# A change to a kernel

A Trainium2 kernel in raw Bass. Each change is traced through the code before it is run; then its result is given, and at the end why.

## The inputs

From the reference program:

~~~python
D_MODEL = 1024
BATCH = 1
SEQ = 256
DEPTH = 1
N_MIXERS = 2
EPS = 1e-6
ATT_Q_HEADS = 16
ATT_KV_HEADS = 4
ATT_GROUP = ATT_Q_HEADS // ATT_KV_HEADS
ATT_HEAD_DIM = 64
WINDOW = 128
ATT_BLOCK = 128
REL_BUCKETS = 32
REL_MAX_DIST = 128
RET_HEADS = 4
RET_QK_DIM = D_MODEL // RET_HEADS
RET_V_DIM = 2 * RET_QK_DIM
RET_CHUNK = 128
ROPE_BASE = 10000.0
FFN_HIDDEN = -(-8 * D_MODEL // (3 * 256)) * 256
DEPTH_2 = 2
GRID_W = 64
CTX_LEN = 256
LN_EPS = 1e-5
HEAD_DIM = 64
N_HEADS_A = D_MODEL // (2 * HEAD_DIM)
V_DIM = 2 * HEAD_DIM
QK_W = N_HEADS_A * 2 * HEAD_DIM
V_W = N_HEADS_A * V_DIM
ATTN_OUT = V_W
ATTN_SCALE = HEAD_DIM ** -0.5
Q_BLOCK = 128
ROPE_AXIS_PAIRS = HEAD_DIM // 4
CHUNK = 128
SGU_GROUPS = 4
SGU_W = D_MODEL // 2
SGU_GC = SGU_W // SGU_GROUPS
AB_IN = 2 * QK_W + V_W + 2 * SGU_W
AB_OUT = ATTN_OUT + SGU_W
AB_SPLITS = [QK_W, 2 * QK_W, 2 * QK_W + V_W, 2 * QK_W + V_W + SGU_W]
POOL_WINDOWS = (2, 4, 8, 16)
N_POOL_GROUPS = len(POOL_WINDOWS)
P_HEADS = 8
def setup_inputs(seed=0):
    out = dict(first_inputs(seed))
    for name, value in second_inputs(seed + 1).items():
        if name != "x":
            out[name + "_2"] = value
    return out
def setup_inputs(seed=0):
    import zlib
    import numpy as np
    out = dict(_drawn_inputs(seed))
    spreads = {}
    factors = {'att_sink': 64.0,
     'mix_norm_pre': 3.535,
     'mix_norm_post': 2.702,
     'ffn_norm_post': 3.246,
     'ada_b_2': 2.995,
     'diff_lam_2': 5.476,
     'diff_norm_g_2': 23.652,
     'sgu_ln_g_2': 22.225,
     'sgu_ln_b_2': 45.488,
     'sgu_b_2': 7.431,
     'pool_scale_2': 4.878}
    for name, (base, spread) in spreads.items():
        noise = np.random.default_rng([zlib.crc32(name.encode()), seed]).standard_normal(out[name].shape)
        drawn = base * np.exp(spread * noise) if base else spread * noise
        out[name] = __import__('jax').numpy.asarray(drawn.astype(out[name].dtype))
    for name, factor in factors.items():
        out[name] = (out[name] * factor).astype(out[name].dtype)
    return out
~~~

## The kernel

This version passes the check below. Parts that the changes do not touch are left out, as marked.

~~~python
from contextlib import ExitStack
import numpy as np
import concourse.bass as bass
from concourse import mybir
F32 = mybir.dt.float32
F32R = mybir.dt.float32r
U32 = mybir.dt.uint32
I32 = mybir.dt.int32
ALU = mybir.AluOpType
ACT = mybir.ActivationFunctionType
X = mybir.AxisListType.X
D = 1024
EPS = 1e-6
LN_EPS = 1e-5
ALPHA = 4.0 ** 0.25
# ... lines 16 to 21 stand in the diff
class Once:
    def __init__(self, e):
        self.e, self.seen = e, {}
    def wait_ge(self, sem, value):
        if self.seen.get(id(sem), 0) < value:
            self.e.wait_ge(sem, value)
            self.seen[id(sem)] = value
def vada(m):
    return m + 1 + min(max(m - 23, 0), 8)
def make_plan():
    plan = []
    P = lambda *t: plan.append(t)
    turn = [0]
    def bank(rot):
        turn[0] += 1
        return rot[turn[0] % len(rot)]
    def ada(*ms):
# ... lines 39 to 136 stand in the diff
    five = (0, 1, 2, 6, 7)
    at = {0: [43], 1: [44], 2: [45], 3: [46], 4: [47], 6: [48, 49], 7: [50], 8: [51, 52], 9: [53], 10: [54],
          11: [55], 13: [56, 57], 14: [58, 59]}
    ctx = iter(range(8))
    rope, pend = 0, None
    for i in range(16):
        n = IN + i
        P("ldw", n + 2)
        if i < 15:
# ... lines 146 to 152 stand in the diff
            if i == 12:
                P("mod", 7, 3, 0)
# ... lines 155 to 157 left out
        b = bank(five)
# ... lines 159 to 169 left out
    at = {5: 60, 6: 61, 7: 62, 8: 63, 10: 64, 11: 65, 12: 66, 13: 67, 14: 68, 15: 69, 16: 70}
    for n in range(19):
        if n < 16:
            P("ds", n)
        if 0 <= n - 1 < 16:
            P("dn", n - 1)
# ... lines 176 to 187 stand in the diff
            P("mod", 8, 5, 0)
        if 0 <= n - 2 < 16:
            P("dt", n - 2)
        if 0 <= n - 3:
            P("do", n - 3)
            if (n - 3) % 8 == 7:
# ... lines 194 to 200 stand in the diff
        n = AO + i
        if n + 2 < END:
            P("ldw", n + 2)
        if i == 0:
            ada(71)
# ... lines 206 to 221 left out
    def keys_part(ly, s4):
# ... lines 223 to 225 left out
        def chunk(i, lo, hi):
            b = bank(high)
            if hi - lo == 256:
                for k in (0, 4):
                    P("pq", ly, s4, i, lo, hi, k, k + 4, b)
                    yield
            else:
                P("pq", ly, s4, i, lo, hi, 0, 8, b)
            P("pqe", ly, s4, i, lo, hi, b)
            yield
# ... lines 236 to 379 left out
        own = (k, ring == "g")
# ... lines 381 to 384 left out
class Count:
    def __init__(self):
        self.n = 0
# ... lines 388 to 394 stand in the diff
        self.at, count = {}, {}
        self.bank, self.ev, self.rs, self.rn = {}, {}, {}, {}
        self.tt_p, self.tt_a, self.tt_v = {}, {}, {}
        self.last_pq, self.pq_of, self.pqe_for, self.rope_part = {}, {}, {}, {}
        ev = rs = rn = tp = ta = tv = pq = 0
        for kind, *a in plan:
# ... lines 401 to 437 left out
            if kind == "pqe":
                ly, s4, i, lo, hi, b = a
# ... lines 440 to 449 left out
def build(nc, I, out):
    ctx = ExitStack()
    with ctx:
        BASE = 16512
        plan = make_plan()
        nth = Places(plan)
        where = tenants(plan)
        def at(name, kb, shape, dt=F32):
            return nc.alloc_sbuf_tensor_at(name, shape, dt, offset=BASE + int(kb * 1024))
# ... lines 459 to 465 left out
        def sem(name):
            return ctx.enter_context(nc.semaphore(name))
        XS = at("XS", 0, [128, 2, D])
        H = at("H", 8, [128, 2, D])
        R = [at(f"R{i}", 16 + 4 * i, [128, D]) for i in range(6)]
        CP = at("CP", 40, [128, 912])
        ident, cosT, sinT = CP[:, 0:128], CP[:, 128:384], CP[:, 384:640]
        rotM, iota, flip = CP[:, 640:768], CP[:, 768:784], CP[:, 784:912]
        ACC = at("ACC", 44, [128, 2048])
        junk = at("junk", 60, [128, 1024])[:, :]
        XH, XL = at("XH", 64, [128, 8, 256], F32R), at("XL", 72, [128, 8, 256], F32R)
        WH = [at(f"WH{i}", 104 + 16 * i, [128, 2048], F32R) for i in range(2)]
        WL = [at(f"WL{i}", 112 + 16 * i, [128, 2048], F32R) for i in range(2)]
        XT = at("XT", 204, [128, 3, 256])
        QT, KT, VV = at("QT", 136, [128, 8, 256]), at("KT", 144, [128, 2, 256]), at("VV", 146, [128, 2, 256])
        BE = at("BE", 148, [128, 16, 384])
# ... lines 482 to 487 stand in the diff
        ACX = at("ACX", 190, [128, 2048])
        CH, CL = at("CH", 136, [128, 8, 256], F32R), at("CL", 144, [128, 8, 256], F32R)
# ... lines 490 to 509 left out
        SM = at("SM", 200, [128, 3, 128])
        ones, one8 = sb("ones", [128, 128]), sb("one8", [128, 8])
        zero8, gn8 = sb("zero8", [128, 8]), sb("gn8", [128, 8])
        C1, C2, C3 = sb("C1", [128, 128]), sb("C2", [128, 128]), sb("C3", [128, 128])
        CS = sb("CS", [128, 24])
        MC = [sb(f"MC{i}", [128, 48]) for i in range(3)]
# ... lines 516 to 521 left out
        SK = sb("SK", [128, 16])
# ... lines 523 to 529 left out
        lam = st[:, 16:17]
        PS = ctx.enter_context(nc.psum_tensor("PS", [128, 8, 512], F32))
# ... lines 532 to 553 left out
        def chunk(x, i, t):
            return x[:, i, t * 128:(t + 1) * 128]
        def heads(ap):
            return ap.rearrange("p (a b) -> p a b", a=8)
        units = [(s2, i, t) for s2 in range(2) for i in range(4) for t in range(2)]
        order = [(t, hd) for t in range(2) for hd in range(8)]
        d_cp, d_x, d_sm, d_sm2, d_tab, d_sk, d_td, d_be = (sem("d_" + n) for n in (
            "cp", "x", "sm", "sm2", "tab", "sk", "td", "be"))
        d_ctx, d_lam, d_gn, d_r5, d_r1, d_k, d_out = (sem("d_" + n) for n in (
# ... lines 563 to 576 stand in the diff
         v_hsq, v_hn, v_fold, v_sc, v_rb, v_rn, v_tt, v_r7, v_sub, v_ei, v_gt, v_h, v_x, v_cols, v_dot) = (
             sem("v_" + n) for n in (
                 "own", "small", "ms", "rs", "nm", "ada", "mod", "lo", "g", "xtm", "xtl", "sk", "bias", "as", "am",
                 "ad", "an", "ao", "gc", "nb", "add", "ff", "ffl", "s12", "rp", "rope", "lam", "gn", "gm", "gvn",
# ... lines 581 to 608 left out
        XTS = [(H, XH, XL, G1c, MC[0]), (H, XH, XL, G2c, MC[0][:, 24:32]), (XS, XH, XL, G1c, MC[1]),
               (H, CH, CL, G1c[:, 8:16], MX), (H, XH, XL, gn8, zero8)]
        def xuse(i, c):
# ... lines 612 to 618 stand in the diff
                return I["k_ffi"][n - FI]
            if n < IN:
                return I["ffn_w_out"][0][256 * (n - FO):256 * (n - FO) + 256, :].rearrange("(k p) n -> p k n", p=128)
            if n < AO:
                return I["k_win"][WIN_ORDER[n - IN]]
# ... lines 624 to 637 left out
        def _(e):
            w = Once(e)
            for kind, *a in plan:
# ... lines 641 to 680 left out
                elif kind == "ldctx":
                    w.wait_ge(v_add, 4)
                    e.dma_start(H[:, :, :], I["ctx_2"].rearrange("b (t p) d -> p (b t) d", p=128)).then_inc(d_ctx, 16)
                elif kind == "lam":
                    w.wait_ge(v_add, 4)
# ... lines 686 to 692 stand in the diff
                    e.dma_start(wsT, I["k_sguT"].rearrange("g q p -> q g p")).then_inc(d_gn, 16)
# ... lines 694 to 720 left out
        def _(e):
            w = Once(e)
            for kind, *a in plan:
                if kind == "init":
# ... lines 725 to 736 left out
                    e.dma_start(tabk[:, :], I["k_tab"]).then_inc(d_tab, 16)
                    e.dma_start(relb[:, :], I["rel_bias"]).then_inc(d_tab, 16)
                    e.dma_start(SK[:, :], spread(I["att_sink"][0:1, :])).then_inc(d_sk, 16)
                elif kind == "bias":
                    w.wait_ge(v_bias, 1)
# ... lines 742 to 755 stand in the diff
                    e.tensor_scalar(gn8[:, :], zero8[:, :], GN[:, 0:1], None, ALU.add).then_inc(g_gn8, 1)
                elif kind == "ga":
# ... lines 758 to 760 left out
                    w.wait_ge(v_ei, nth("rt", ly, t, j // 16, 5))
# ... lines 762 to 768 left out
        def _(e):
            w = Once(e)
            def act(o, i, f, **kw):
                return e.activation(o, i, f, **kw)
# ... lines 773 to 775 left out
            for kind, *a in plan:
# ... lines 777 to 800 left out
                elif kind == "split":
                    n = a[0]
                    d, arrived, count = slot("ldw", n)
                    for i in range(2):
                        z = slice(1024 * i, 1024 * i + 1024)
                        w.wait_ge(arrived, count)
                        if n >= 2:
                            w.wait_ge(p_part, n - 1)
                        act(WH[n % 2][:, z], d[:, z], ACT.Copy).then_inc(a_hi, 1)
                elif kind == "xt":
                    i, c, b = a
                    src, dh, dl, scale, bias = XTS[i]
# ... lines 813 to 819 stand in the diff
                            w.wait_ge(v_g, 1 if i == 0 else 2) if i < 2 else w.wait_ge(v_s12, i - 1)
                        if u >= 3:
                            w.wait_ge(v_xtl, u - 2)
                        act(z, PS[:, b, 0:256], ACT.Identity, scale=scale[:, c:c + 1],
                            bias=bias[:, c:c + 1]).then_inc(a_xtm, 1)
# ... lines 825 to 829 left out
                    if i == 4:
                        w.wait_ge(p_part, AO)
                    act(dh[:, c, :], z, ACT.Copy).then_inc(a_xth, 1)
                elif kind == "evac":
# ... lines 834 to 848 stand in the diff
                        z = SIL[g % 3]
                        if half == 0:
                            if g >= 3:
                                w.wait_ge(v_ffl, g - 2)
                            w.wait_ge(v_ao, 16)
# ... lines 854 to 880 left out
                elif kind == "as":
                    n = a[0]
                    P, z = Pb[n % 4], ZB[:, n % 4, :]
                    w.wait_ge(v_am, n + 1)
                    for j in range(2):
# ... lines 886 to 904 stand in the diff
                    if r < 2:
# ... lines 906 to 918 left out
                    act(heads(via), col.unsqueeze(2).to_broadcast([128, 8, 128]), ACT.Identity,
                        bias=ones[:, 0:1] if plus else 0.0).then_inc(a_rv, 1)
# ... lines 921 to 996 left out
                elif kind == "pqe":
                    ly, s4, i, lo, hi, b = a
# ... lines 999 to 1018 left out
                elif kind == "pie":
                    t, s2, b = a
# ... lines 1021 to 1032 left out
        def _(e):
            w = Once(e)
            own = Count()
            def rstd(z, n, eps, place):
                e.tensor_scalar(z, z, 1.0 / n, eps, ALU.mult, ALU.add).then_inc(v_ms, 1)
                w.wait_ge(a_rt, place)
                e.reciprocal(z, z).then_inc(v_rs, 1)
                w.wait_ge(v_rs, place)
            def res_norm(name, t, y, row):
                n = nth.rn[name]
# ... lines 1043 to 1049 stand in the diff
                e.bn_stats(bs[:, t, 0, :], XS[:, t, 0:512])
                e.bn_stats(bs[:, t, 1, :], XS[:, t, 512:1024]).then_inc(v_own, 1)
# ... lines 1052 to 1065 left out
            def low(dl, z, dh, u):
                w.wait_ge(a_xth, u + 1)
                e.tensor_tensor(dl, z, dh.bitcast(F32), ALU.subtract).then_inc(v_xtl, 1)
            for kind, *a in plan:
                if kind == "init":
                    w.wait_ge(p_small, 1)
# ... lines 1072 to 1086 stand in the diff
                    if r == 0:
# ... lines 1088 to 1109 left out
                elif kind == "ada":
                    m = a[0]
                    d, arrived, count = slot("lda", m)
                    both = 24 <= m < 32
                    w.wait_ge(arrived, count)
                    w.wait_ge(a_cs, 1)
                    for x in range(2 if both else 1):
                        dst, col = (ACX, 16) if x else (ACC, 0 if m < 24 else 8)
                        sc = CS[:, col + m % 8:col + m % 8 + 1]
                        if m % 8 == 0:
# ... lines 1120 to 1126 stand in the diff
                            e.scalar_tensor_tensor(out=dst[:, :], in0=d[:, :], scalar=sc, in1=dst[:, :], op0=ALU.mult,
                                                   op1=ALU.add).then_inc(v_ada, 1)
                elif kind == "mod":
# ... lines 1130 to 1135 left out
                    bias = (C1 if i < 3 else C2)[:, o:o + 16]
# ... lines 1137 to 1154 left out
                elif kind == "s12":
                    w.wait_ge(v_mod, 5)
                    e.tensor_scalar(G1c[:, 0:8], MC[1][:, 8:16], 1.0, None, ALU.add).then_inc(v_s12, 1)
                    e.tensor_scalar(G1c[:, 8:16], MX[:, 8:16], 1.0, None, ALU.add).then_inc(v_s12, 1)
                elif kind == "xt":
                    i, c, b = a
# ... lines 1161 to 1167 stand in the diff
                            w.wait_ge(v_g, i + 1)
                        else:
# ... lines 1170 to 1177 stand in the diff
                        low(dl[:, c, :], XT[:, u % 3, :], dh[:, c, :], u)
                elif kind == "evac":
                    n = a[0]
                    if FI <= n < FO and (n - FI) % 2:
                        g = (n - FI) // 2
# ... lines 1183 to 1188 left out
                        w.wait_ge(a_ff, g + 1)
                        e.tensor_tensor(GL[:, 2 * g:2 * g + 2, :].rearrange("p a b -> p (a b)"), z[:, :], h.bitcast(F32),
                                        ALU.subtract).then_inc(v_ffl, 1)
# ... lines 1192 to 1209 stand in the diff
                    n = a[0]
                    z = ZB[:, n % 4, :]
                    w.wait_ge(a_as, n + 1)
                    e.tensor_tensor(z[:, 8:10], z[:, 4:6], z[:, 6:8], ALU.add).then_inc(v_own, 1)
                    w.wait_ge(v_own, own.up())
                    e.reciprocal(z[:, 10:12], z[:, 8:10]).then_inc(v_an, 1)
                elif kind == "ao":
# ... lines 1217 to 1224 stand in the diff
                    w.wait_ge(v_mod, 3)
                    e.tensor_tensor(MC[0][:, 40:48], MC[0][:, 40:48], C1[:, 96:104], ALU.mult).then_inc(v_gc, 1)
                elif kind == "addn":
# ... lines 1228 to 1234 stand in the diff
                        w.wait_ge(v_nb, 2 * r + t + 1)
                        e.tensor_tensor(XS[:, t, :], XS[:, t, :], H[:, t, :], ALU.add).then_inc(v_add, 1)
                elif kind == "lam":
# ... lines 1238 to 1336 left out
                elif kind == "fold":
                    ly = a[0]
# ... lines 1339 to 1345 stand in the diff
                    w.wait_ge(d_r5, 16 * (2 * ly + 1))
                    e.tensor_tensor(R[2][:, :], R[2][:, :], R[5][:, :], ALU.mult).then_inc(v_fold, 1)
# ... lines 1348 to 1382 left out
                elif kind in ("tt", "bte"):
                    t = a[1] if kind == "tt" else a[0]
                    for half in range(2) if kind == "tt" else (a[1],):
                        if not nth.on_dve(kind, t, half):
                            continue
                        if kind == "tt":
                            w.wait_ge(p_tt, nth.tt_p["tt", *a, half])
                            scale, bias = G2c2[:, 0:8], G2c2[:, 8:16]
# ... lines 1391 to 1515 left out
        def _(e):
            w = Once(e)
            free = {b: [] for b in range(8)}
            def take(b):
                for s, n in free[b]:
                    w.wait_ge(s, n)
            def mm3(o, lh, ll, rh, rl, first, last):
# ... lines 1523 to 1541 stand in the diff
                    p = mm3(PS[:, b, t * 256:(t + 1) * 256], chunk(xh, k, t), chunk(xl, k, t), h[:, z], l[:, z], k == 0,
                            k == 7)
                return p
            def out_part(n, i, nk, x):
                h, l = WH[n % 2], WL[n % 2]
                steps = [(k, t) for k in range(2) for t in range(2)]
                if 2 * i + 2 == nk:
                    steps.sort(key=lambda s: s[1])
                for s, (k, t) in enumerate(steps):
                    kk = 2 * i + k
                    xh, xl = x(kk, t)
                    w.wait_ge(a_hi, 2 * n + k + 1)
                    w.wait_ge(v_lo, 2 * n + k + 1)
                    for j in range(2):
                        b = 4 + 2 * t + j
                        z = slice(k * 1024 + j * 512, k * 1024 + j * 512 + 512)
                        if kk == 0:
                            take(b)
                        p = mm3(PS[:, b, :], xh, xl, h[:, z], l[:, z], kk == 0, kk == nk - 1)
                    if 2 * i + 2 == nk and s == 1:
                        p.then_inc(p_y, 1)
                return p
            def both(xh, xl):
                return lambda i, t: (chunk(xh, i, t), chunk(xl, i, t))
            def xin(i, t):
                return both(XH, XL)(i, t) if i < 8 else both(GSH, GSL)(i - 8, t)
            for kind, *a in plan:
                if kind == "init":
                    w.wait_ge(d_sm, 128)
                    w.wait_ge(d_cp, 16)
                    e.transpose(PS[:, 0, 0:128], SM[:, 0, :], ident).then_inc(p_small, 1)
                    free[0] = [(v_small, 1)]
# ... lines 1574 to 1587 stand in the diff
                    w.wait_ge(g_init, 2)
                    w.wait_ge(v_ada, vada(8 * MOD_SLICE[s] + 7))
                    take(b)
                    for j in range(16):
                        p = e.matmul(PS[:, b, col + j:col + j + 1], src[:, j * 128:(j + 1) * 128], ones[:, 0:1],
# ... lines 1593 to 1599 stand in the diff
                        w.wait_ge(a_nm, i + 1)
# ... lines 1601 to 1608 left out
                    for t in range(2):
                        p = e.transpose(PS[:, b, t * 128:(t + 1) * 128], src[:, t, c * 128:(c + 1) * 128], ident)
                    p.then_inc(p_xt, 1)
                    free[b] = [(a_xtm if c % 2 else v_xtm, 4 * i + c // 2 + 1)]
                elif kind == "gemm":
# ... lines 1614 to 1638 stand in the diff
                        w.wait_ge(a_ff, 11)
                        w.wait_ge(v_ffl, 11)
                        p = out_part(n, n - FO, 22, both(GH, GL))
# ... lines 1642 to 1664 stand in the diff
                    else:
                        w.wait_ge(a_xth, 44)
                        w.wait_ge(v_xtl, 44)
                        p = out_part(n, n - AO, 12, xin)
                    p.then_inc(p_part, 1)
                elif kind == "addn":
                    for t in range(2):
                        free[4 + 2 * t] = free[5 + 2 * t] = [(v_nb, 2 * a[0] + t + 1)]
# ... lines 1673 to 1712 stand in the diff
                    w.wait_ge(a_rv, r + 1)
                    take(b)
                    for c in range(4):
                        p = e.matmul(PS[:, b, c * 128:(c + 1) * 128], via[:, (4 * q + c) * 128:(4 * q + c + 1) * 128],
                                     ident, start=True, stop=True)
# ... lines 1718 to 1725 left out
                elif kind == "ds":
# ... lines 1727 to 1730 left out
                    for m in range(2):
                        hp, b = slice(64 * m, 64 * m + 64), 2 * (n % 2) + m
# ... lines 1733 to 1909 left out
    band = np.zeros((4, 256, 256), np.float64)
# ... lines 1911 to 1915 left out
    band = band.reshape(4, 2, 128, 256).transpose(2, 0, 1, 3).reshape(128, 2048).astype(f)
# ... lines 1917 to 1933 left out
    arrays["k_wqkv"] = tiled(_np.concatenate([wq, wqkv[:, 1024:]], axis=1))
# ... lines 1935 to 1953 left out
~~~

## The check

Each version is built for the chip and then run in the instruction-level simulator with its race detector on. The run must end, and the outputs must be finite and agree with the reference within bounds. A version can fail by a data race, a semaphore race, a deadlock, NaN or inf, wrong values, a read of memory that it has not written, or a refusal by the build. The simulator fills memory that was never written with NaN and refuses most reads of bytes that still belong to an earlier tile.

## Change 1, to the kernel above

~~~diff
--- before.py
+++ after.py
@@ -16,6 +16,7 @@
 HID = 2816
 NEG = -1e30
 QKV, WO, FI, FO, IN, AO, END = 0, 6, 10, 32, 43, 59, 65
+QKV_ORDER = [0, 1, 4, 5, 2, 3]
 WIN_ORDER = list(range(8)) + [14, 15, 12, 13] + list(range(8, 12))
 MOD_SLICE = [0, 1, 2, 3, 3, 4, 5, 6, 7, 8]
 RING = list(range(2, 11)) + [13, 14, 15]
@@ -39,98 +40,113 @@
         for m in ms:
             P("lda", m)
             P("ada", m)
-    low = (0, 1, 2)
+    def xt(i, c, b):
+        P("xp", i, c, b)
+        P("xt", i, c, b)
+    def row(w, h, b):
+        if h == 0:
+            P("rowv", w)
+        else:
+            P("rowp", w, h - 1, b)
+            P("rowa", w, h - 1, b)
+    low, first = (0, 1, 2), (0, 1, 2, 4, 5, 6, 7, 3)
     P("init")
     P("rms", 0)
     P("normed", 0)
-    ada(*range(8))
+    for c in range(8):
+        if c < 7:
+            P("xp", 0, c, first[c])
+    ada(*range(6))
+    P("bias")
+    P("be")
+    ada(6)
+    P("small2")
+    ada(7)
     P("mod", 0, 3, 0)
+    P("xp", 0, 7, 3)
     for n in (0, 1):
         P("ldw", n)
         P("split", n)
     P("g", 1)
     for c in range(8):
-        P("xt", 0, c, bank(low))
-    P("small2")
-    P("bias")
-    for n in range(QKV, WO):
+        P("xt", 0, c, first[c])
+    for n in range(4):
         P("ldw", n + 2)
-        if n < 5:
-            ada(8 + n)
-        P("gemm", n, bank(low))
+        ada(8 + n)
+        P("gemm", n, (0, 1, 2, 4)[n])
         P("evac", n)
         P("split", n + 2)
-    P("be")
-    step = iter([13, 14, 15, -1, 16, 17, 18, 19, 20, 21, 22, 23, -2])
+    gemms = {0: 4, 2: 5, 7: WO, 11: WO + 1, 15: WO + 2, 18: WO + 3}
+    splits = {2: WO, 4: WO + 1, 9: WO + 2, 13: WO + 3, 17: FI}
     for n in range(19):
         if n < 16:
             P("as", n)
+        if n in gemms:
+            k = gemms[n]
+            P("ldw", k + 2)
+            if k < WO:
+                P("gemm", k, 1 + k)
+                P("evac", k)
+            else:
+                P("gemm", k)
         if 0 <= n - 1 < 16:
             P("an", n - 1)
-        m = next(step, None)
-        if m is not None:
-            if m < 0:
-                P("mod", -m, 7, 256)
-            else:
-                ada(m)
+        if n < 4:
+            ada(12 + n)
+        elif n == 5:
+            P("mod", 1, 3, 0)
+        elif 6 <= n < 14:
+            ada(10 + n)
+        elif n == 15:
+            P("mod", 2, 3, 0)
+            P("gc")
+        if n in splits:
+            P("split", splits[n])
         if 0 <= n - 2 < 16:
             P("at", n - 2)
         if 0 <= n - 3:
             P("ao", n - 3)
-    P("gc")
-    def row(w, h):
-        if h == 0:
-            P("rowv", w)
-        else:
-            P("rowp", w, h - 1, 3)
-            P("rowa", w, h - 1, 3)
-    for i in range(4):
-        n = WO + i
-        P("ldw", n + 2)
-        if i < 3:
-            row(0, i)
-            ada(24 + i)
-        P("gemm", n)
-        if i < 3:
-            P("split", n + 2)
+        if n >= 16:
+            row(0, n - 16, 0)
     P("rms", 1)
     P("addn", 0)
     P("rms", 2)
     P("normed", 1)
     P("g", 2)
     for c in range(8):
-        P("xt", 1, c, bank(low))
+        xt(1, c, bank(low))
     P("split", FI + 1)
-    at = {0: 27, 2: 28, 4: 29, 6: 30, 8: 31, 12: 32, 14: 33, 16: 34, 18: 35, 20: 36}
+    at = {2 * k: 24 + k for k in range(8)} | {18: 32, 20: 33}
     for i in range(22):
         n = FI + i
         P("ldw", n + 2)
         if i < 3:
-            row(1, i)
+            row(1, i, 3)
         if i in at:
             ada(at[i])
-        if i == 10:
+        if i == 16:
             P("mod", 3, 3, 0)
             P("mod", 4, 3, 0)
         P("gemm", n, bank(low))
         P("evac", n)
         P("split", n + 2)
     P("s12")
-    at = {1: 37, 3: 38, 4: 39, 7: 40, 8: 41, 9: 42}
+    at = {0: 34, 1: 35, 2: 36, 3: 37, 4: 38, 5: 39, 8: 40, 9: 41}
     for i in range(11):
         n = FO + i
         P("ldw", n + 2)
         if i in at:
             ada(at[i])
-        if i == 5:
+        if i == 7:
             P("mod", 5, 3, 0)
         P("gemm", n)
         if i < 10:
             P("split", n + 2)
+    ada(42)
     P("rms", 3)
     P("addn", 1)
     for c in range(8):
-        P("xt", 2, c, bank(low))
+        xt(2, c, bank(low))
     P("ldctx")
     P("lam")
     P("split", IN + 1)
@@ -146,7 +162,7 @@
             for _ in range(3):
                 c = next(ctx, None)
                 if c is not None:
-                    P("xt", 3, c, bank(five))
+                    xt(3, c, bank(five))
             ada(*at.get(i, []))
             if i == 5:
                 P("mod", 6, 3, 0)
@@ -176,12 +192,7 @@
         if 1 <= n < 5:
             P("gate", n - 1)
         if 5 <= n < 17:
-            w, h = 2 + (n - 5) // 3, (n - 5) % 3
-            if h == 0:
-                P("rowv", w)
-            else:
-                P("rowp", w, h - 1, 5)
-                P("rowa", w, h - 1, 5)
+            row(2 + (n - 5) // 3, (n - 5) % 3, 5)
         if n in at:
             ada(at[n])
         if n == 9:
@@ -194,7 +205,7 @@
                 P("hn", (n - 3) // 8)
     P("gn8")
     for c in range(8):
-        P("xt", 4, c, bank(low))
+        xt(4, c, bank(low))
     P("fold", 0)
     P("sc", 0)
     for i in range(6):
@@ -388,7 +399,7 @@
     def up(self):
         self.n += 1
         return self.n
-NAME = {"xt": 3, "mod": 2, "gemm": 2, "evac": 2, "rowp": 3, "rowa": 3, "pi": 4, "pie": 3, "band": 2, "grp": 2,
+NAME = {"xp": 3, "xt": 3, "mod": 2, "gemm": 2, "evac": 2, "rowp": 3, "rowa": 3, "pi": 4, "pie": 3, "band": 2, "grp": 2,
         "btp": 3, "bte": 3, "pqe": 5}
 class Places:
     def __init__(self, plan):
@@ -482,6 +493,8 @@
         Pb = [at(f"P{i}", 172 + 2 * i, [128, 2, 256]) for i in range(4)]
         PTb = [at(f"PT{i}", 180 + 2 * i, [128, 4, 128]) for i in range(2)]
         ZB = at("ZB", 184, [128, 4, 16])
+        AOH, AOL = at("AOH", 8, [128, 8, 256], F32R), at("AOL", 194, [128, 8, 256], F32R)
+        FL = [at(f"FL{i}", 202 + i, [128, 2, 128]) for i in range(2)]
         tabk, relb, tabs = at("tabk", 186, [32, 1024]), at("relb", 190, [32, 16]), at("tabs", 191, [16, 512])
         GH, GL = at("GH", 136, [128, 22, 256], F32R), at("GL", 158, [128, 22, 256], F32R)
         SIL = [at(f"SIL{i}", 180 + 2 * i, [128, 512]) for i in range(3)]
@@ -563,14 +576,14 @@
             "ctx", "lam", "gn", "r5", "r1", "k", "out"))
         d_slot = [sem(f"d_slot{k}") for k in range(len(WS))]
         d_gath = {k: sem(f"d_gath{k}") for k in RING}
-        g_init, g_an, g_gn8 = (sem("g_" + n) for n in ("init", "an", "gn8"))
+        g_init, g_gn8 = (sem("g_" + n) for n in ("init", "gn8"))
         (p_small, p_mod, p_xt, p_bias, p_part, p_y, p_as, p_at, p_ao, p_row, p_rope, p_ds, p_dt, p_do, p_gate, p_tt,
          p_pq, p_rt, p_dg, p_pi, p_band, p_grp, p_po) = (sem("p_" + n) for n in (
              "small", "mod", "xt", "bias", "part", "y", "as", "at", "ao", "row", "rope", "ds", "dt", "do", "gate",
              "tt", "pq", "rt", "dg", "pi", "band", "grp", "po"))
-        (a_cs, a_sq, a_rt, a_nm, a_hi, a_xtm, a_xth, a_ev, a_ff, a_as, a_at, a_ao, a_rv, a_row, a_lam, a_gsq, a_ds,
+        (a_cs, a_sq, a_rt, a_nm, a_hi, a_xtm, a_xth, a_ev, a_ff, a_as, a_fl, a_at, a_ao, a_rv, a_row, a_lam, a_gsq, a_ds,
          a_dt, a_hsq, a_tt, a_pq, a_ex, a_ge, a_cg, a_dg, a_pi, a_band, a_grp) = (sem("a_" + n) for n in (
-             "cs", "sq", "rt", "nm", "hi", "xtm", "xth", "ev", "ff", "as", "at", "ao", "rv", "row", "lam", "gsq",
+             "cs", "sq", "rt", "nm", "hi", "xtm", "xth", "ev", "ff", "as", "fl", "at", "ao", "rv", "row", "lam", "gsq",
              "ds", "dt", "hsq", "tt", "pq", "ex", "ge", "cg", "dg", "pi", "band", "grp"))
         (v_own, v_small, v_ms, v_rs, v_nm, v_ada, v_mod, v_lo, v_g, v_xtm, v_xtl, v_sk, v_bias, v_as, v_am, v_ad, v_an,
          v_ao, v_gc, v_nb, v_add, v_ff, v_ffl, v_s12, v_rp, v_rope, v_lam, v_gn, v_gm, v_gvn, v_gb, v_gx, v_dm, v_dn,
@@ -612,7 +625,7 @@
             return 8 * i + c + (4 if i == 4 else 0)
         def part_src(n):
             if n < WO:
-                return I["k_wqkv"][n]
+                return I["k_wqkv"][QKV_ORDER[n]]
             if n < FI:
                 return I["k_wo"][256 * (n - WO):256 * (n - WO) + 256, :].rearrange("(k p) n -> p k n", p=128)
             if n < FO:
@@ -686,7 +699,7 @@
                     e.dma_start(lamb, I["diff_lam_2"].rearrange("a f d -> a (f d)").partition_broadcast(128)
                                 .rearrange("p a n -> p (a n)")).then_inc(d_lam, 16)
                 elif kind == "gn" and a[0] == 0:
-                    w.wait_ge(p_xt, nth("xt", 3, 7))
+                    w.wait_ge(p_xt, nth("xp", 3, 7))
                     e.dma_start(lnr[:, 0:512], spread(I["sgu_ln_g_2"][0:1, :])).then_inc(d_gn, 16)
                     e.dma_start(lnr[:, 512:1024], spread(I["sgu_ln_b_2"][0:1, :])).then_inc(d_gn, 16)
                     e.dma_start(H[:, 1, 512:1024], spread(I["sgu_b_2"].rearrange("a g n -> a (g n)"))).then_inc(d_gn, 16)
@@ -742,14 +755,7 @@
                     e.dma_start(tab_d[:, :], tabs[:, :]).then_inc(d_td, 16)
                 elif kind == "be":
                     w.wait_ge(d_td, 16)
-                    w.wait_ge(v_xtl, 8)
                     e.dma_start(BE[:, :, :], bass.AP(tab_d, 0, [[1, 128], [512, 16], [1, 384]])).then_inc(d_be, 16)
-                elif kind == "an":
-                    n = a[0]
-                    P, z = Pb[n % 4], ZB[:, n % 4, :]
-                    w.wait_ge(v_an, n + 1)
-                    e.tensor_scalar(P[:, 0, :], P[:, 0, :], z[:, 10:11], None, ALU.mult)
-                    e.tensor_scalar(P[:, 1, :], P[:, 1, :], z[:, 11:12], None, ALU.mult).then_inc(g_an, 1)
                 elif kind == "gn8":
                     w.wait_ge(v_gn, 1)
                     w.wait_ge(g_init, 4)
@@ -813,7 +819,7 @@
                     u = xuse(i, c)
                     z = XT[:, u % 3, :]
                     if c % 2:
-                        w.wait_ge(p_xt, nth("xt", i, c))
+                        w.wait_ge(p_xt, nth("xp", i, c))
                         if i == 4:
                             w.wait_ge(g_gn8, 1)
                         else:
@@ -834,15 +840,15 @@
                     n = a[0]
                     b = a[1] if len(a) > 1 else nth.bank[n]
                     w.wait_ge(p_part, n + 1)
-                    if n < 4:
+                    if n < WO and QKV_ORDER[n] < 4:
                         for m in range(2):
-                            o = QT[:, 2 * n + m, :].rearrange("p (t n) -> p t n", t=2)[:, :, ::-1]
+                            o = QT[:, 2 * QKV_ORDER[n] + m, :].rearrange("p (t n) -> p t n", t=2)[:, :, ::-1]
                             q = act(o, PS[:, b, m * 256:(m + 1) * 256].rearrange("p (t n) -> p t n", t=2), ACT.Copy,
                                     scale=0.125)
                         q.then_inc(a_ev, 1)
-                    elif n == 4:
+                    elif n == 2:
                         act(KT[:, :, :], two(b), ACT.Copy).then_inc(a_ev, 1)
-                    elif n == 5:
+                    elif n == 3:
                         act(VV[:, :, :], two(b), ACT.Copy).then_inc(a_ev, 1)
                     elif n < FO:
                         g, half = (n - FI) // 2, (n - FI) % 2
@@ -886,19 +892,26 @@
                         act(P[:, j, :], P[:, j, :], ACT.Exp, bias=z[:, j:j + 1], accum_out=z[:, 4 + j:5 + j])
                     w.wait_ge(v_ad, n + 1)
                     act(z[:, 6:8], z[:, 2:4], ACT.Exp).then_inc(a_as, 1)
+                elif kind == "an":
+                    n = a[0]
+                    z = ZB[:, n % 4, :]
+                    w.wait_ge(v_an, n + 1)
+                    if n >= 2:
+                        w.wait_ge(p_at, n - 1)
+                    act(FL[n % 2][:, 0, :], flip, ACT.Copy, scale=z[:, 10:11])
+                    act(FL[n % 2][:, 1, :], flip, ACT.Copy, scale=z[:, 11:12]).then_inc(a_fl, 1)
                 elif kind == "at":
                     n = a[0]
                     w.wait_ge(p_at, n + 1)
                     if n >= 2:
                         w.wait_ge(p_ao, n - 1)
-                    act(PTb[n % 2][:, :, :], PS[:, 4 + n % 2, :].rearrange("p (j k) -> p j k", j=4), ACT.Copy).then_inc(
+                    act(PTb[n % 2][:, :, :], PS[:, 2, :].rearrange("p (j k) -> p j k", j=4), ACT.Copy).then_inc(
                         a_at, 1)
                 elif kind == "ao":
                     n = a[0]
                     s2, i, t = units[n]
                     w.wait_ge(p_ao, n + 1)
-                    w.wait_ge(p_part, WO)
-                    act(chunk(XH, 4 * s2 + i, t), PS[:, 6 + n % 2, 0:128], ACT.Copy).then_inc(a_ao, 1)
+                    act(chunk(AOH, 4 * s2 + i, t), PS[:, 3, 0:128], ACT.Copy).then_inc(a_ao, 1)
                 elif kind == "rowv":
                     r = a[0]
                     col, dst, via, plus = ROWS[r]
@@ -1043,7 +1056,7 @@
                 e.tensor_tensor(H[:, t, :], y, row[:, :], ALU.mult).then_inc(v_rb, 1)
                 w.wait_ge(v_rb, n)
                 if name == ("rn", 0, t):
-                    w.wait_ge(p_xt, nth("xt", 2, 7))
+                    w.wait_ge(p_xt, nth("xp", 2, 7))
                 e.scalar_tensor_tensor(out=XS[:, t, :], in0=XS[:, t, :], scalar=ALPHA, in1=H[:, t, :],
                                        op0=ALU.mult, op1=ALU.add).then_inc(v_own, 1)
                 w.wait_ge(v_own, own.up())
@@ -1072,15 +1085,15 @@
                     e.tensor_copy(C1[:, :], PS[:, 0, 0:128]).then_inc(v_small, 1)
                 elif kind == "small2":
                     w.wait_ge(p_small, 2)
-                    e.tensor_copy(C2[:, :], PS[:, 1, 0:128]).then_inc(v_small, 1)
+                    e.tensor_copy(C2[:, :], PS[:, 3, 0:128]).then_inc(v_small, 1)
                     w.wait_ge(p_small, 3)
-                    e.tensor_copy(C3[:, :], PS[:, 2, 0:128]).then_inc(v_small, 1)
+                    e.tensor_copy(C3[:, :], PS[:, 3, 0:128]).then_inc(v_small, 1)
                 elif kind == "bias":
                     w.wait_ge(d_sk, 16)
                     e.tensor_scalar(SK[:, :], SK[:, :], -1.0, None, ALU.mult).then_inc(v_sk, 1)
                     w.wait_ge(p_bias, 1)
                     w.wait_ge(d_tab, 32)
-                    e.tensor_tensor(tabs[:, :], PS[0:16, 2, :], tabk[0:16, 512:1024], ALU.add).then_inc(v_bias, 1)
+                    e.tensor_tensor(tabs[:, :], PS[0:16, 3, :], tabk[0:16, 512:1024], ALU.add).then_inc(v_bias, 1)
                 elif kind == "rms":
                     r = a[0]
                     src = XS[:, 1, :] if r % 2 == 0 else yb(1)
@@ -1120,7 +1133,7 @@
                             if m:
                                 w.wait_ge(p_mod, m // 8 + (1 if m > 24 else 0))
                             if m == 24:
-                                w.wait_ge(p_ao, 16)
+                                w.wait_ge(p_part, FI)
                             e.tensor_scalar(dst[:, :], d[:, :], sc, None, ALU.mult).then_inc(v_ada, 1)
                         else:
                             w.wait_ge(v_ada, vada(m - 1) - (1 - x if both else 0))
@@ -1161,7 +1174,7 @@
                     src, dh, dl, scale, bias = XTS[i]
                     u = xuse(i, c)
                     if c % 2 == 0:
-                        w.wait_ge(p_xt, nth("xt", i, c))
+                        w.wait_ge(p_xt, nth("xp", i, c))
                         if i == 4:
                             w.wait_ge(g_gn8, 1)
                         elif i < 2:
@@ -1170,8 +1183,8 @@
                             w.wait_ge(v_s12, i - 1)
                         if u >= 3:
                             w.wait_ge(v_xtl, u - 2)
-                        e.tensor_scalar(XT[:, u % 3, :], PS[:, b, 0:256], scale[:, c:c + 1], bias[:, c:c + 1], ALU.mult,
-                                        ALU.add).then_inc(v_xtm, 1)
+                        e.tensor_scalar(XT[:, u % 3, :], PS[:, b, 0:256], scale[:, c:c + 1],
+                                        bias[:, c:c + 1], ALU.mult, ALU.add).then_inc(v_xtm, 1)
                     if c:
                         low(dl[:, c - 1, :], XT[:, (u - 1) % 3, :], dh[:, c - 1, :], u - 1)
                     if c == 7:
@@ -1192,18 +1205,20 @@
                 elif kind == "as":
                     n = a[0]
                     s2, i, t = units[n]
-                    b, h, off = 2 * (n % 2), 8 * s2 + i, 128 - 128 * t
-                    P, z = Pb[n % 4][:, :, :], ZB[:, n % 4, :]
+                    h, off = 8 * s2 + i, 128 - 128 * t
+                    P, z = Pb[n % 4], ZB[:, n % 4, :]
                     w.wait_ge(p_as, n + 1)
                     w.wait_ge(d_be, 16)
                     if n >= 4:
                         w.wait_ge(p_at, n - 3)
-                    e.tensor_tensor(P, PS[:, b:b + 2, 0:256], BE[:, h:h + 5:4, off:off + 256], ALU.add).then_inc(v_as, 1)
-                    w.wait_ge(v_as, n + 1)
-                    e.tensor_reduce(z[:, 0:2], P, X, ALU.max, negate=True).then_inc(v_own, 1)
-                    w.wait_ge(v_own, own.up())
+                    for j in range(2):
+                        e.tensor_tensor_reduce(P[:, j, :], PS[:, j, 0:256],
+                                               BE[:, h + 4 * j, off:off + 256], 1.0, -3e38, ALU.add, ALU.max,
+                                               z[:, 12 + j:13 + j]).then_inc(v_as, 1)
+                    w.wait_ge(v_as, 2 * n + 2)
                     w.wait_ge(v_sk, 1)
-                    e.tensor_tensor(z[:, 0:2], z[:, 0:2], SK[:, h:h + 5:4], ALU.min).then_inc(v_am, 1)
+                    e.scalar_tensor_tensor(out=z[:, 0:2], in0=z[:, 12:14], scalar=-1.0, in1=SK[:, h:h + 5:4],
+                                           op0=ALU.mult, op1=ALU.min).then_inc(v_am, 1)
                     w.wait_ge(v_am, n + 1)
                     e.tensor_tensor(z[:, 2:4], z[:, 0:2], SK[:, h:h + 5:4], ALU.subtract).then_inc(v_ad, 1)
                 elif kind == "an":
@@ -1217,8 +1232,8 @@
                     n = a[0]
                     s2, i, t = units[n]
                     w.wait_ge(a_ao, n + 1)
-                    e.tensor_tensor(chunk(XL, 4 * s2 + i, t), PS[:, 6 + n % 2, 0:128],
-                                    chunk(XH, 4 * s2 + i, t).bitcast(F32), ALU.subtract).then_inc(v_ao, 1)
+                    e.tensor_tensor(chunk(AOL, 4 * s2 + i, t), PS[:, 3, 0:128],
+                                    chunk(AOH, 4 * s2 + i, t).bitcast(F32), ALU.subtract).then_inc(v_ao, 1)
                 elif kind == "gc":
                     w.wait_ge(v_mod, 2)
                     e.tensor_tensor(MC[0][:, 16:24], MC[0][:, 16:24], C1[:, 88:96], ALU.mult).then_inc(v_gc, 1)
@@ -1228,7 +1243,7 @@
                     r = a[0]
                     so = 2 + 4 * r
                     w.wait_ge(a_row, 2 + 2 * r)
-                    w.wait_ge(p_xt, nth("xt", r, 7))
+                    w.wait_ge(p_xt, nth("xp", r, 7))
                     for t in range(2):
                         e.scalar_tensor_tensor(out=H[:, t, :], in0=yb(t), scalar=st[:, so + t:so + t + 1],
                                                in1=R[r][:, :], op0=ALU.mult, op1=ALU.mult).then_inc(v_nb, 1)
@@ -1339,7 +1354,7 @@
                     w.wait_ge(d_r1, 16 * (2 * ly + 1))
                     w.wait_ge(a_row, 10 if ly == 0 else 18)
                     if ly == 0:
-                        w.wait_ge(p_xt, nth("xt", 4, 7))
+                        w.wait_ge(p_xt, nth("xp", 4, 7))
                     e.tensor_tensor(H[:, 0, :], R[1][:, :], R[2][:, :], ALU.mult).then_inc(v_own, 1)
                     w.wait_ge(v_own, own.up())
                     e.tensor_tensor(R[3][:, :], R[3][:, :], H[:, 0, :], ALU.add)
@@ -1523,19 +1538,26 @@
                 e.matmul(o, lh, rh, start=first, stop=False)
                 e.matmul(o, lh, rl, start=False, stop=False)
                 return e.matmul(o, ll, rh, start=False, stop=last)
-            def to_t(n, xh, xl, b):
+            def turned(i, k):
+                w.wait_ge(a_xth, xuse(i, k) + 1)
+                w.wait_ge(v_xtl, xuse(i, k) + 1)
+            def to_t(n, i, b):
                 h, l = WH[n % 2], WL[n % 2]
+                xh, xl = XTS[i][1:3]
                 for m in range(2):
                     for k in range(8):
+                        turned(i, k)
                         z = slice(k * 256 + m * 128, k * 256 + m * 128 + 128)
                         w.wait_ge(a_hi, 2 * n + k // 4 + 1)
                         w.wait_ge(v_lo, 2 * n + k // 4 + 1)
                         p = mm3(PS[:, b, m * 256:(m + 1) * 256], h[:, z], l[:, z], xh[:, k, :], xl[:, k, :], k == 0,
                                 k == 7)
                 return p
-            def to_n(n, xh, xl, b, t):
+            def to_n(n, i, b, t):
                 h, l = WH[n % 2], WL[n % 2]
+                xh, xl = XTS[i][1:3]
                 for k in range(8):
+                    turned(i, k)
                     z = slice(k * 256, k * 256 + 256)
                     w.wait_ge(a_hi, 2 * n + k // 4 + 1)
                     w.wait_ge(v_lo, 2 * n + k // 4 + 1)
@@ -1574,14 +1596,14 @@
                 elif kind == "small2":
                     w.wait_ge(d_sm2, 144)
                     for z in (1, 2):
-                        take(z)
-                        e.transpose(PS[:, z, 0:128], SM[:, z, :], ident).then_inc(p_small, 1)
-                        free[z] = [(v_small, z + 1)]
+                        take(3)
+                        e.transpose(PS[:, 3, 0:128], SM[:, z, :], ident).then_inc(p_small, 1)
+                        free[3] = [(v_small, z + 1)]
                 elif kind == "bias":
                     w.wait_ge(d_tab, 32)
-                    take(2)
-                    e.matmul(PS[0:16, 2, :], relb[:, :], tabk[:, 0:512], start=True, stop=True).then_inc(p_bias, 1)
-                    free[2] = [(v_bias, 1)]
+                    take(3)
+                    e.matmul(PS[0:16, 3, :], relb[:, :], tabk[:, 0:512], start=True, stop=True).then_inc(p_bias, 1)
+                    free[3] = [(v_bias, 1)]
                 elif kind == "mod":
                     s, b, col = a
                     src = ACX if s == 4 else ACC
@@ -1593,7 +1615,7 @@
                                      start=True, stop=True)
                     p.then_inc(p_mod, 1)
                     free[b] = [(v_mod, s + 1)]
-                elif kind == "xt":
+                elif kind == "xp":
                     i, c, b = a
                     src = XTS[i][0]
                     if i < 2:
@@ -1614,25 +1636,22 @@
                     n = a[0]
                     if n < WO:
                         b = a[1]
-                        w.wait_ge(a_xth, 8)
-                        w.wait_ge(v_xtl, 8)
                         take(b)
-                        if n < 5:
-                            p = to_t(n, XH, XL, b)
+                        if QKV_ORDER[n] < 5:
+                            p = to_t(n, 0, b)
                         else:
                             for t in range(2):
-                                p = to_n(n, XH, XL, b, t)
+                                p = to_n(n, 0, b, t)
                         free[b] = [(a_ev, nth.ev[n])]
                     elif n < FI:
-                        w.wait_ge(a_ao, 16)
-                        w.wait_ge(v_ao, 16)
-                        p = out_part(n, n - WO, 8, both(XH, XL))
+                        c = 4 * (n - WO) + 4
+                        w.wait_ge(a_ao, c)
+                        w.wait_ge(v_ao, c)
+                        p = out_part(n, n - WO, 8, both(AOH, AOL))
                     elif n < FO:
                         b = a[1]
-                        w.wait_ge(a_xth, 16)
-                        w.wait_ge(v_xtl, 16)
                         take(b)
-                        p = to_t(n, XH, XL, b)
+                        p = to_t(n, 1, b)
                         half = (n - FI) % 2
                         free[b] = [(v_ff, (n - FI) // 2 + 1)] if half else [(a_ev, nth.ev[n])]
                     elif n < IN:
@@ -1642,23 +1661,19 @@
                     elif n < AO:
                         _, b, c = a
                         x = in_kind(n)
-                        w.wait_ge(a_xth, 24)
-                        w.wait_ge(v_xtl, 24)
                         if c is not None:
-                            w.wait_ge(a_xth, 32)
-                            w.wait_ge(v_xtl, 32)
                             take(c)
                         if x == "k":
-                            to_t(n, CH, CL, c)
+                            to_t(n, 3, c)
                         elif x == "v":
                             for t in range(2):
-                                to_n(n, CH, CL, c, t)
+                                to_n(n, 3, c, t)
                         take(b)
                         if x in "qku":
-                            p = to_t(n, XH, XL, b)
+                            p = to_t(n, 2, b)
                         else:
                             for t in range(2):
-                                p = to_n(n, XH, XL, b, t)
+                                p = to_n(n, 2, b, t)
                         free[b] = [(a_ev, nth.ev[n])]
                         if c is not None:
                             free[c] = [(a_ev, nth.ev[n] - 1)]
@@ -1673,40 +1688,39 @@
                 elif kind == "as":
                     n = a[0]
                     s2, i, t = units[n]
-                    b = 2 * (n % 2)
-                    w.wait_ge(a_ev, nth.ev[4])
+                    w.wait_ge(a_ev, nth.ev[5 if s2 else 2])
                     for j in range(2):
                         hp = slice(64 * j, 64 * j + 64)
-                        take(b + j)
-                        p = e.matmul(PS[:, b + j, 0:256], QT[hp, 4 * s2 + i, t * 128:(t + 1) * 128], KT[hp, s2, :],
-                                     start=True, stop=True)
-                        free[b + j] = [(v_as, n + 1)]
+                        take(j)
+                        p = e.matmul(PS[:, j, 0:256], QT[hp, 4 * s2 + i, t * 128:(t + 1) * 128],
+                                     KT[hp, s2, :], start=True, stop=True)
                     p.then_inc(p_as, 1)
+                    free[0], free[1] = [(v_as, 2 * n + 1)], [(v_as, 2 * n + 2)]
                 elif kind == "at":
                     n = a[0]
-                    P, b = Pb[n % 4], 4 + n % 2
-                    w.wait_ge(g_an, n + 1)
+                    P, b = Pb[n % 4], 2
+                    w.wait_ge(a_fl, n + 1)
                     take(b)
                     for q in range(4):
                         j, kb = q // 2, q % 2
-                        p = e.matmul(PS[:, b, q * 128:(q + 1) * 128], P[:, j, kb * 128:(kb + 1) * 128], flip, start=True,
-                                     stop=True)
+                        p = e.matmul(PS[:, b, q * 128:(q + 1) * 128], P[:, j, kb * 128:(kb + 1) * 128], FL[n % 2][:, j, :],
+                                     start=True, stop=True)
                     p.then_inc(p_at, 1)
                     free[b] = [(a_at, n + 1)]
                 elif kind == "ao":
                     n = a[0]
                     s2, i, t = units[n]
-                    PT, o = PTb[n % 2], 6 + n % 2
+                    PT = PTb[n % 2]
                     w.wait_ge(a_at, n + 1)
-                    w.wait_ge(a_ev, nth.ev[5])
-                    take(o)
+                    w.wait_ge(a_ev, nth.ev[3])
+                    take(3)
                     for j in range(2):
                         g = 2 * s2 + j
                         for kb in range(2):
-                            p = e.matmul(PS[64 * j:64 * j + 64, o, 0:128], VV[:, kb, g * 64:(g + 1) * 64],
+                            p = e.matmul(PS[64 * j:64 * j + 64, 3, 0:128], VV[:, kb, g * 64:(g + 1) * 64],
                                          PT[:, 2 * j + kb, :], start=(kb == 0), stop=(kb == 1))
                     p.then_inc(p_ao, 1)
-                    free[o] = [(v_ao, n + 1)]
+                    free[3] = [(v_ao, n + 1)]
                 elif kind == "rowp":
                     r, q, b = a
                     via = ROWS[r][2]
~~~

### Trace

1. Hunks in diff order.
   - Constants: `QKV_ORDER = [0, 1, 4, 5, 2, 3]` is added.
   - Plan: `xt` splits into `xp` (PE transpose) and `xt` (ACT/DVE). Banks `first` = 0,1,2,4,5,6,7,3 are used for i=0. `bias`, `be` and `small2` move up.
   - Attention loop: QKV gemms 4, 5 and the four WO gemms move into it through `gemms` and `splits`. `row` becomes a helper, and ada/mod steps shift.
   - NAME gains `xp`.
   - Buffers: `AOH` at 8, `AOL` at 194, `FL` at 202 and 203.
   - Semaphores: `g_an` goes, `a_fl` comes.
   - Pool: `be` loses `v_xtl` 8, and `an` is removed.
   - ACT: evac is renumbered, a new `an` fills FL, `at` reads bank 2, and `ao` reads bank 3 into AOH and drops `p_part, WO`.
   - DVE: `small2` and `bias` use bank 3. `ada` 24 waits `p_part, FI`. `as` uses `tensor_tensor_reduce` with two `v_as` increments. `ao` writes AOL.
   - PE: `turned` waits per chunk. Score banks are 0 and 1, `at` uses 2, `ao` uses 3, and the WO gemm waits `c = 4 * (n - WO) + 4`.

2. Names for `xp`. NAME counts the kind itself ("mod": 2 for `mod, s`), so "xp": 3 names `xp, i, c`. `xp` and `xt` occur in the same (i, c) order, so old and new counts for `p_xt` agree. Any hidden use of `nth("xt", ...)` would get the same number.

3. Opening banks. `xp` c=0..6 fill 0,1,2,4,5,6,7. Bank 3 goes to `bias`, then `small2` twice, `mod` 0, and `xp` c=7. PE chains them: `free[3] = [(v_bias, 1)]`, then `v_small` 2, `v_small` 3, `v_mod` 1, each taken before the next write. DVE meets bias, ada 6, small2, ada 7, mod in the same order. Gemms 0..3 take banks 0,1,2,4 after `v_xtm` 1, `a_xtm` 1, `v_xtm` 2, `a_xtm` 2. The sequence is consistent.

4. `turned(i, k)` waits for `xuse(i,k)+1`. For i=0 the last is 8, for i=1 it is 16, for i=2 it is 24 and for i=3 it is 32, the old constants at the final chunk. The per-chunk waits cover each operand read by `to_t` and `to_n`.

5. QKV renumbering. Parts 0,1 are Q, 2 is source 4 (K), 3 is source 5 (V), and 4,5 are source 2,3. Evac matches: `n == 2` writes KT, `n == 3` writes VV, and part 4 writes QT chunks 4 and 5. Scores wait `nth.ev[2]` for s2=0 and `nth.ev[5]` for s2=1. Unit 8 is the first with s2=1 and comes after gemm 5 at n=2.

6. Memory of the new buffers.
   - AOH covers 8 to 16 KiB, which is H. `xp` 0 reads H on PE before any `p_ao`, so the first ACT write follows it.
   - AOL covers 194 to 202 KiB and overlaps SM (200 to 201.5). SM's transposes are earlier on PE than the `p_ao` that leads to AOL writes.
   - AOL also overlaps ACX (190 to 198), which first takes ada 24. `w.wait_ge(p_part, FI)` puts that after all ten parts.
   - FL ends at 204, where XT begins.
   - Hidden allocations and weight slots are not printed, so nothing is concluded about them, nor about `be`'s dropped wait.

7. Softmax scalars. Is `z[:, 12:14]` in range? ZB's last dimension is 16. Both reductions increment `v_as`, so unit n waits 2n+2. PE frees bank 0 at 2n+1 and bank 1 at 2n+2. Negating the maximum and taking the minimum with SK (already -sink) gives the old bias. Each reduction has one PSUM and one SBUF tensor, within the one-PSUM-input limit that the Trainium skill's page on PSUM states for VectorE. The call's argument order is not shown by any printed line of the earlier kernel.

8. FL reuse: `an` n waits `p_at` n-1, so transpose n-2 has finished reading FL[n % 2]. ZB reuse: DVE unit n waits `p_at` n-3. That follows `a_fl` n-3 and thus ACT's read of `z[:, 10:12]` for unit n-4. Scaling flip per row (the contracted partition) scales each row of P, as the Pool multiply did.

9. Splits in the loop. Split 6 at n=2 waits `p_part` 5, which gemm 4 at n=0 gives. Split 7 at n=4 waits `p_part` 6, from gemm 5 at n=2. Split 8 at n=9 waits 7, from gemm 6 at n=7. Split 9 at n=13 waits 8, from gemm 7 at n=11. Split 10 at n=17 waits 9, from gemm 8 at n=15. All producers stand earlier in the plan.

10. WO gemms against `ao`. Within one trip the plan emits `P("gemm", k)` near the top and `P("ao", n - 3)` near the bottom. Each `ao` on ACT increments `a_ao` once, after `w.wait_ge(p_ao, n + 1)`.
    - n=7: gemm 6, c = 4. Trips 3..6 emitted ao 0..3, count 4. Satisfied.
    - n=11: gemm 7, c = 8. ao 0..7 are emitted. Satisfied.
    - n=15: gemm 8, c = 12. ao 0..11 are emitted. Satisfied.
    - n=18: gemm 9, c = 4 * 3 + 4 = 16. Trips 3..17 emitted ao 0..14, count 15. Unit 15's `ao` is emitted at the end of this same trip, after the gemm.

11. Can another path supply the sixteenth increment? PE runs `for kind, *a in plan` in order. Its gemm 9 branch executes `w.wait_ge(a_ao, c)` with 16; `Once` has seen only 12, so the wait is emitted. The PE matmuls of `ao` 15, which carry the sixteenth `p_ao`, come after that wait on the same queue. ACT's `ao` 15 waits `p_ao` 16 before its `a_ao` increment, and DVE's waits `a_ao` 16. So PE waits on ACT while ACT waits on PE. The TensorE reordering that the Trainium skill's page on matmul describes pulls only LDWEIGHTS ahead, while matmuls keep program order, so it cannot free this wait.

12. Remaining places. The row 0 steps at n=16..18 use bank 0, freed by `v_as` 31; their via buffer is in left-out lines. FI, FO and IN gemms only trade whole waits for per-chunk ones. `row` with banks 3 and 5 reproduces the former calls.

13. Weighing. The only certain fault is the n=18 cycle, present on every schedule: gemm WO+3 needs all sixteen attention units and is queued before the last one's product. The hidden slot layout behind `be` leaves a possible earlier race, but no printed line shows one. The forecast is a deadlock with PE held on `a_ao` 16.

Verdict before the run: it deadlocks (chance of passing: 3 in 100).

### Result

The version deadlocked.

~~~text
DeadlockException: Deadlock detected!
simulate(): machine quiescent with 15 timeline(s) still parked — deadlock:
  Core 0: PE waits for ACT, ACT waits for PE.
  Core 0: PE is stuck at I-12847 (EventSemaphore, just before kernel.py:1538): a_ao (Sem180) is 15 and must be >= 16. ACT I-2908 (Activation, kernel.py:778) would add 1, but ACT is stuck at it.
  Core 0: ACT is stuck at I-2908 (Activation, kernel.py:778): p_
~~~

## Trying a fix

Steps 10 and 11 found it: PE is held on `a_ao` at 15, needing 16, the count gemm `WO + 3` asks for in trip 18; ACT's cut wait starts with `p_`, likely `p_ao`. The repair must queue that gemm after `ao` 15.

~~~diff
--- before.py
+++ after.py
@@ -77,5 +77,5 @@
         P("evac", n)
         P("split", n + 2)
-    gemms = {0: 4, 2: 5, 7: WO, 11: WO + 1, 15: WO + 2, 18: WO + 3}
+    gemms = {0: 4, 2: 5, 7: WO, 11: WO + 1, 15: WO + 2}
     splits = {2: WO, 4: WO + 1, 9: WO + 2, 13: WO + 3, 17: FI}
     for n in range(19):
@@ -109,4 +109,6 @@
         if n >= 16:
             row(0, n - 16, 0)
+    P("ldw", WO + 5)
+    P("gemm", WO + 3)
     P("rms", 1)
     P("addn", 0)
~~~

All sixteen `ao` units now precede the last output gemm on PE, ACT and DVE, so 16 can be reached. Its weights come from split 9 in trip 13, and split 11 still follows it. Loads and parts keep their order and counts. The risk lies in faults the deadlock hid: row 0's left-out `via` buffer might share H with `AOH`, and the overlaps of `AOL`, `be` and the weight slots rest on left-out lines. Chance of passing: 72 in 100.

The patched version passed the check.

The run confirms the cure: all sixteen `ao` units now stand before the wait for 16, and no second fault showed; the patched version was not run on a chip. Given up is the place of gemm `WO + 3` inside the loop; the other three `WO` gemms stay there. By the printed plan it could also stand in trip 18 between `P("ao", n - 3)` and the row step. The name `p_ao` and the risk over `via` rested on left-out text or lines.

## Why change 1 failed

The rule that decides the case, that a wait whose increment depends on later work of the same queue never ends, follows from the code and the message. Before the change the four WO gemms stood in a loop of their own after the attention loop, so their wait for all sixteen units came behind the last unit's matmuls. A chip would hang too: the Trainium skill's page on TensorE states that matmuls start and complete in program order and only LDWEIGHTS is pulled ahead.

The trace in hindsight. The forecast was right. Steps 10 and 11 decided it. Two steps slip, neither on a point the verdict rests on. Step 12 says that the FO gemms trade whole waits for per-chunk ones, but they keep `w.wait_ge(a_ff, 11)` and `w.wait_ge(v_ffl, 11)`; only the FI and IN gemms change. Step 1 says that `row` becomes a helper, but it was one already: it moves up and gains a bank argument. Step 6 left the hidden allocations and `be`'s dropped `v_xtl` wait open, step 7 the argument order of `tensor_tensor_reduce`, and step 12 the via buffer of the row steps. The patched version keeps these lines, so its pass settles them for the check only; on a chip they are not run.

To carry over. When work that waits on a semaphore is moved within an in-order queue, count at each wait the increments that do not depend, directly or through another engine, on work queued behind that wait. The wait can end only if they reach its count. In a software-pipelined loop, check this for each trip, the last one included.
